# A change to a kernel

A Trainium2 kernel in Tile. Each change is traced through the code before it is run; then its result is given, and at the end why.

## The inputs

From the reference program:

~~~python
D_MODEL = 1024
BATCH = 1
SEQ = 2048
DEPTH = 1
MIX_WIDTH = D_MODEL
HEAD_DIM = 64
RWKV_WIDTH = MIX_WIDTH // 2
ATTN_WIDTH = MIX_WIDTH - RWKV_WIDTH
RWKV_HEADS = RWKV_WIDTH // HEAD_DIM
ATTN_HEADS = ATTN_WIDTH // HEAD_DIM
DECAY_LORA = 64
AAA_LORA = 64
GATE_LORA = 128
DILATED_PAIRS = ((128, 1), (512, 4), (2048, 16))
ATTN_BLOCK = 128
D_FF = -(-8 * D_MODEL // (3 * 256)) * 256
NORM_EPS = 1e-6
GN_EPS = 64e-5
RWKV_SHIFT_COLS = 3 * RWKV_WIDTH + DECAY_LORA + AAA_LORA + GATE_LORA
IN_COLS = RWKV_SHIFT_COLS + 3 * ATTN_WIDTH
kernel_name = 'hybrid_rwkv7_dilated_attn'
_first_inputs = setup_inputs
_narrow_inputs = setup_inputs
~~~

The reference program's inputs, by name, type and shape:

~~~text
x: float32 [1, 2048, 1024]
mix_norm_g: float32 [1, 1024]
w_in: float32 [1, 1024, 3328]
mu_shift: float32 [1, 1792]
decay_w0: float32 [1, 512]
decay_w2: float32 [1, 64, 512]
iclr_a0: float32 [1, 512]
iclr_a2: float32 [1, 64, 512]
gate_g2: float32 [1, 128, 512]
k_k: float32 [1, 512]
k_a: float32 [1, 512]
r_k: float32 [1, 8, 64]
ln_x_w: float32 [1, 512]
ln_x_b: float32 [1, 512]
attn_out_g: float32 [1, 512]
w_out: float32 [1, 1024, 1024]
ffn_norm_g: float32 [1, 1024]
w_gate: float32 [1, 1024, 2816]
w_up: float32 [1, 1024, 2816]
w_down: float32 [1, 2816, 1024]
final_norm_g: float32 [1024]
~~~

## The kernel

This version passes the check below. Parts that the changes do not touch are left out, as marked.

~~~python
import math
from contextlib import ExitStack
import concourse.bass as bass
import concourse.tile as tile
from concourse import mybir
from concourse.masks import make_identity
from concourse._compat import with_exitstack
F32 = mybir.dt.float32
F32R = mybir.dt.float32r
BF16 = mybir.dt.bfloat16
AF = mybir.ActivationFunctionType
ALU = mybir.AluOpType
AX = mybir.AxisListType
PSUM = bass.MemoryType.PSUM
DRAM = bass.MemoryType.DRAM
P = 128
S = 2048
D = 1024
KT = D // P
W = 512
HEADS = 8
HD = 64
TB = 512
NB = S // TB
CH = 64
NCH = TB // CH
NT = TB // P
NPAIR = W // P
D_FF = 2816
FT = D_FF // P
EPS = 1e-6
GN_EPS = 64e-5
LOGC = -0.5 * math.exp(-0.5)
SHIFT_TILES = 14
BR = ((128, 1), (512, 4), (2048, 16))
NEG = -1.0e30
def f32(ap):
    return ap.bitcast(F32)
# ... lines 39 to 66 left out
):
# ... lines 68 to 71 left out
    out2 = out[0]
    w_in2 = w_in[0]
    def dump(name, ap, idx=None):
        if name in dbg:
            dst = dbg[name] if idx is None else dbg[name][idx]
            nc.sync.dma_start(out=dst, in_=ap)
    dram = ctx.enter_context(tc.tile_pool(name="dram", bufs=1, space=DRAM))
    qT = dram.tile([W, S], F32, name="qT")
    kT = dram.tile([W, S], F32, name="kT")
    vN = dram.tile([S, HEADS, HD + 1], F32, name="vN")
    yA = dram.tile([S, W], F32, name="yA")
    cst = ctx.enter_context(tc.tile_pool(name="cst", bufs=1))
    ident = cst.tile([P, P], F32, name="ident")
    make_identity(nc, ident)
    neg_half = cst.tile([P, 16], F32, name="neg_half")
    nc.gpsimd.memset(neg_half, -0.5)
    amask = cst.tile([P, 2 * P], BF16, name="amask")
    mask4 = cst.tile([P, P // 4, 4], BF16, name="mask4")
    def build_masks():
        res = cst.tile([P, 4], F32, name="res")
        nc.vector.tensor_reduce(out=res, in_=ident.rearrange("p (a c) -> p c a", c=4), axis=AX.X, op=ALU.max)
        nc.vector.tensor_scalar(out=res, in0=res, scalar1=-1.0, scalar2=-NEG, op0=ALU.add, op1=ALU.mult)
        nc.vector.tensor_copy(out=mask4, in_=res.unsqueeze(1).to_broadcast([P, P // 4, 4]))
        nc.gpsimd.memset(amask, 0.0)
        m4 = mask4.rearrange("p a c -> p (a c)")
        for m, sign in ((amask[:, 0:P], 1), (amask[:, P:], -1), (m4, -1)):
            nc.gpsimd.affine_select(
                out=m, in_=m, pattern=[[sign, P]], base=0, channel_multiplier=-sign,
                compare_op=ALU.is_ge, fill=NEG,
            )
# ... lines 102 to 112 left out
    vec = cst.tile([P, nrow], F32, name="vec")
    col = {}
    at_ = 0
    for name, _, n in rows:
# ... lines 117 to 119 left out
    def rms_inv(pool, ss, scale, eps, who):
        n = ss.shape[-1]
        t = pool.tile([P, n], F32, name=f"{who}_t", bufs=2)
        nc.vector.tensor_scalar(out=t, in0=ss, scalar1=scale, scalar2=eps, op0=ALU.mult, op1=ALU.add)
        r = pool.tile([P, n], F32, name=f"{who}_r", bufs=2)
        nc.gpsimd.tensor_tensor(out=r, in0=t, in1=neg_half[:, :n], op=ALU.pow)
        return r
    def drive(dense, messy, done=(), hand_over=False, rest=True):
        debt, wait = 0.0, None
        for req in messy:
            if wait in done:
                wait = None
            if isinstance(req, tuple):
                while req not in done:
                    next(dense)
                debt = 0.0
                continue
            debt += req
            while debt > 0:
                cost = next(dense, None) if wait is None else 0.0
                if cost is None and hand_over:
                    return
                if isinstance(cost, tuple):
                    if cost not in done:
                        wait = cost
                    continue
                if wait or cost is None:
                    debt = 0.0
                    break
                debt -= cost
        if rest:
            for _ in dense:
                pass
    class Weights:
        def __init__(self, pool, srcs, raw_bufs, bufs):
            self.pool, self.srcs, self.raw_bufs, self.bufs = pool, srcs, raw_bufs, bufs
            self.raw, self.ready, self.loaded, self.split = [], [], 0, 0
        def load(self):
            if self.loaded < len(self.srcs):
                src = self.srcs[self.loaded]
                raw = self.pool.tile([P] + list(src.shape[1:]), F32, name="wraw", tag="wraw", bufs=self.raw_bufs)
                nc.sync.dma_start(out=raw, in_=src)
                self.raw.append(raw)
                self.loaded += 1
        def halve(self):
            if self.split < len(self.srcs):
# ... lines 166 to 168 left out
                hi = self.pool.tile(list(raw.shape), F32R, name="whi", tag="whi", bufs=self.bufs)
                nc.scalar.copy(out=hi, in_=raw)
                lo = self.pool.tile(list(raw.shape), F32R, name="wlo", tag="wlo", bufs=self.bufs)
# ... lines 172 to 174 left out
                while self.loaded < self.split + self.raw_bufs - 1 and self.loaded < len(self.srcs):
                    self.load()
        def take(self):
            while len(self.ready) < self.bufs - 1 and self.split < len(self.srcs):
                self.halve()
            return self.ready.pop(0)
    def three(ps, lhs, rhs, first, last):
        nc.tensor.matmul(ps, lhsT=lhs[0], rhs=rhs[0], start=first, stop=False)
        nc.tensor.matmul(ps, lhsT=lhs[0], rhs=rhs[1], start=False, stop=False)
        nc.tensor.matmul(ps, lhsT=lhs[1], rhs=rhs[0], start=False, stop=last)
    STEP = 0.65
    X_LEAD = 5
    EARLY = 60
    Y_LAT0 = 5.0
    Y_LAT = 8.0
    F_COST = 3.0, 1.0, 1.0, 0.0, 0.0
    A_TAIL, A_START, A_FIRST, A_REST, HOLD = 0.5, 0.6, 1.14, 2.0, 1.6
    rwkv_ctx, proj_ctx = ExitStack(), ExitStack()
    chp = rwkv_ctx.enter_context(tc.tile_pool(name="chp", bufs=1, side="right"))
    ps_c = rwkv_ctx.enter_context(tc.tile_pool(name="ps_c", bufs=2, space=PSUM, side="right"))
    ps_y = rwkv_ctx.enter_context(tc.tile_pool(name="ps_y", bufs=1, space=PSUM, side="right"))
    sp = proj_ctx.enter_context(tc.tile_pool(name="sp", bufs=1))
    ps_d = proj_ctx.enter_context(tc.tile_pool(name="ps_d", bufs=2, space=PSUM))
    ps_t = proj_ctx.enter_context(tc.tile_pool(name="ps_t", bufs=2, space=PSUM))
    mgb = sp.tile([P, D], F32, name="mgb")
    nc.scalar.dma_start(out=mgb, in_=mix_norm_g[0:1].to_broadcast([P, D]))
    ones64 = chp.tile([P, CH], F32, name="ones64")
    maskS = chp.tile([P, CH], F32, name="maskS")
    maskI = chp.tile([P, CH], F32, name="maskI")
    headsel = sp.tile([P, 2], F32, name="headsel")
    reset = sp.tile([P, TB], BF16, name="reset")
    g2 = chp.tile([P, W], F32, name="g2")
    wa2 = sp.tile([P, W], F32, name="wa2")
    lnw = chp.tile([P, W], F32, name="lnw")
    lnb = chp.tile([P, W], F32, name="lnb")
    omu = sp.tile([P, SHIFT_TILES], F32, name="omu")
    w0h = sp.tile([P, NPAIR], F32, name="w0h")
    a0h = sp.tile([P, NPAIR], F32, name="a0h")
    kkh_c = sp.tile([P, NPAIR], F32, name="kkh_c")
    kah = sp.tile([P, NPAIR], F32, name="kah")
    kam = sp.tile([P, NPAIR], F32, name="kam")
    carry = sp.tile([P, SHIFT_TILES], F32, name="carry")
    def constants():
        vrow = chp.tile([nrow, P], F32, name="vrow", tag="xs", bufs=1)
        at = 0
        for _, src, n in rows:
# ... lines 221 to 241 left out
        vps = ps_t.tile([P, 512], F32, name="vps", tag="t")
        nc.tensor.transpose(vps[:, :nrow], vrow, ident[:nrow, :nrow])
        nc.vector.tensor_copy(out=vec, in_=vps[:, :nrow])
        for o, src, mul, add in (
            (omu, "mu", -1.0, 1.0), (w0h, "w0", 0.5, 0.0), (a0h, "a0", 0.5, 0.0), (kkh_c, "kk", 0.5, 0.0),
            (kah, "ka", 0.5, 0.0), (kam, "ka", -0.5, 1.0),
        ):
            nc.vector.tensor_scalar(out=o, in0=col[src], scalar1=mul, scalar2=add, op0=ALU.mult, op1=ALU.add)
    def new_suv():
        return chp.tile([P, NPAIR, 2, HD], F32, name="suv", bufs=4)
    ORDER = [12, 0, 4, 1, 5, 2, 6, 3, 7, 8, 9, 10, 11, 13, 22, 23, 24, 25] + list(range(14, 22))
# ... lines 253 to 260 left out
    got, done = {}, set()
    def load_x(b, i):
        rows_ = slice(b * TB + i * P, b * TB + (i + 1) * P)
        if i < 2:
            xt = sp.tile([P, 2, W], F32, name="xt", bufs=2)
            nc.sync.dma_start(out=xt, in_=x2[rows_, :].rearrange("p (h c) -> p h c", h=2))
            return [xt[:, 0], xt[:, 1]]
        halves = []
        for h, tag in enumerate((("L", "tmp"), ("Pi", "ta"))[i - 2]):
            xt = sp.tile([P, W], F32, name=f"xt_{tag}", tag=tag)
            nc.sync.dma_start(out=xt, in_=x2[rows_, h * W : (h + 1) * W])
            halves.append(xt)
        return halves
    def norm_in(halves):
        junk = sp.tile([P, 2, W], BF16, name="junk", tag="rse")
        ss = sp.tile([P, 2], F32, name="ss", bufs=2)
# ... lines 277 to 279 left out
        inv = rms_inv(sp, ss[:, 0:1], 1.0 / D, EPS, "mn")
        def scale():
            for h in range(2):
                pin(nc.vector.scalar_tensor_tensor(
                    out=halves[h], in0=halves[h], scalar=inv, in1=mgb[:, h * W : (h + 1) * W],
                    op0=ALU.mult, op1=ALU.mult,
                ))
        return scale
    def dense_in():
# ... lines 289 to 293 left out
        h_hi = sp.tile([P, KT, TB], F32R, name="h_hi")
        h_lo = sp.tile([P, KT, TB], F32R, name="h_lo")
        def turn_x(i, kq):
            pt = ps_t.tile([P, 4, P], F32, name="pt", tag="t")
            for k in range(4):
                nc.tensor.transpose(pt[:, k, :], xts[i][kq][:, k * P : (k + 1) * P], ident)
            sl = (slice(None), slice(kq * 4, kq * 4 + 4), slice(i * P, (i + 1) * P))
            nc.scalar.copy(out=h_hi[sl], in_=pt)
            nc.vector.tensor_tensor(out=h_lo[sl], in0=pt, in1=f32(h_hi[sl]), op=ALU.subtract)
# ... lines 303 to 307 left out
        for b in range(nblocks):
            t0 = b * TB
            for at, ct in enumerate(ORDER):
# ... lines 311 to 315 left out
                pd = ps_d.tile([P, TB], F32, name="pd", tag="d")
# ... lines 317 to 332 left out
                if ct < SHIFT_TILES:
# ... lines 334 to 337 left out
                    m = sp.tile([P, TB + 1], F32, name="mshift", bufs=1)
                    nc.vector.tensor_copy(out=m[:, 0:1], in_=carry[:, ct : ct + 1])
                    nc.scalar.activation(out=m[:, 1:], in_=pd, func=AF.Copy, scale=col["mu"][:, ct : ct + 1])
                    o = pool.tile([P, TB], F32, name=name, bufs=bufs)
                    nc.vector.scalar_tensor_tensor(
# ... lines 343 to 345 left out
                    if ct == 12:
                        nc.scalar.activation(out=o[0:HD, :], in_=o[0:HD, :], func=AF.Tanh)
                    elif ct == 13:
                        nc.scalar.activation(out=o, in_=o, func=AF.Tanh, scale=0.5)
                        nc.vector.tensor_scalar(out=o, in0=o, scalar1=0.5, scalar2=0.5, op0=ALU.mult, op1=ALU.add)
                    got[b, ct] = o
                else:
                    o = sp.tile([P, TB], F32, name="qkv", bufs=1)
# ... lines 354 to 358 left out
                    else:
                        def turn_v(o=o, ct=ct, t0=t0):
                            pt = ps_t.tile([P, NT, P], F32, name="pv", tag="t")
                            for i in range(NT):
                                nc.tensor.transpose(pt[:, i, :], o[:, i * P : (i + 1) * P], ident)
                            o2 = sp.tile([P, NT, 2, HD + 1], F32, name="vn", bufs=1)
                            nc.gpsimd.memset(o2[:, :, :, HD : HD + 1], 1.0)
                            nc.scalar.copy(out=o2[:, :, :, 0:HD], in_=pt.rearrange("p i (h d) -> p i h d", d=HD))
                            h0 = (ct - 22) * 2
                            nc.scalar.dma_start(
                                out=vN[t0 : t0 + TB, h0 : h0 + 2, :].rearrange("(i p) h d -> p i (h d)", p=P),
                                in_=o2.rearrange("p i h d -> p i (h d)"),
                            )
                        later.append(turn_v)
                done.add((b, ct))
    def rwkv():
        suv_next = new_suv()
        nc.gpsimd.memset(suv_next[0:HD, :, 0, :], 0.0)
        nc.gpsimd.memset(suv_next[HD:P, :, 1, :], 0.0)
        for b in range(nblocks):
# ... lines 379 to 381 left out
            bon = chp.tile([P, NT, HEADS], F32, name="bon", bufs=1)
            pc = chp.tile([P, NCH, NPAIR], F32, name="pc", bufs=2)
            Wt, BKT, front = [], [], {}
            TAB = chp.tile([P, NPAIR * NCH, CH], F32, name="TAB")
            def start_pair(j):
                js = slice(j * P, (j + 1) * P)
                r, kx = got[b, j], got[b, 4 + j]
                zp = ps_t.tile([P, TB], F32, name="zp", tag="t")
                nc.tensor.matmul(zp, lhsT=wa2[0:HD, js], rhs=xwa[0:HD, :], start=True, stop=True)
                L = sp.tile([P, TB], F32, name="L")
                nc.scalar.activation(out=L, in_=zp, func=AF.Tanh, scale=0.5, bias=w0h[:, j : j + 1])
                ap_ = ps_t.tile([P, TB], F32, name="ap_", tag="t")
                nc.tensor.matmul(ap_, lhsT=wa2[HD:P, js], rhs=xwa[HD:P, :], start=True, stop=True)
                odd = j % 2
                ta = (chp if odd else sp).tile(
                    [P, TB], F32, name="ta", tag="bv" if odd else "ta", bufs=2 if odd else 1
                )
                nc.scalar.activation(out=ta, in_=ap_, func=AF.Tanh, scale=0.5, bias=a0h[:, j : j + 1])
                ksq = chp.tile([P, TB], F32, name="ksq", tag="sq")
                nc.scalar.activation(out=ksq, in_=kx, func=AF.Square, scale=col["kk"][:, j : j + 1])
                nc.vector.tensor_scalar(out=L, in0=L, scalar1=1.0, scalar2=None, op0=ALU.add)
                nc.vector.tensor_tensor_scan(out=L, data0=reset, data1=L, initial=0.0, op0=ALU.mult, op1=ALU.add)
                yield Y_SQ
                npz = ps_t.tile([P, NT, 2], F32, name="npz", tag="t")
# ... lines 406 to 409 left out
                n2 = sp.tile([P, NT, 2], F32, name="n2")
                nc.vector.tensor_scalar(out=n2, in0=npz, scalar1=1e-24, scalar2=None, op0=ALU.max)
                rs = sp.tile([P, NT, 2], F32, name="rs")
                nc.gpsimd.tensor_tensor(
                    out=rs.rearrange("p a b -> p (a b)"), in0=n2.rearrange("p a b -> p (a b)"),
                    in1=neg_half[:, : NT * 2], op=ALU.pow,
                )
                Pd = sp.tile([P, NCH, CH + 1], F32, name="Pd")
                nc.gpsimd.memset(Pd[:, :, 0:1], 1.0)
                nc.scalar.activation(
                    out=Pd[:, :, 1:], in_=L.rearrange("p (c t) -> p c t", t=CH), func=AF.Exp, scale=LOGC
                )
                Pi = (chp if odd else sp).tile([P, TB], F32, name="Pi", tag="y" if odd else "Pi", bufs=1)
                nc.scalar.activation(out=Pi, in_=L, func=AF.Exp, scale=-LOGC)
                nc.gpsimd.tensor_scalar(
                    out=pc[:, :, j : j + 1], in0=Pd[:, :, CH : CH + 1], scalar1=1.0, scalar2=None, op0=ALU.mult
                )
                yield Y_F
                rse = sp.tile([P, NT * 2, HD], F32, name="rse", tag="rse")
# ... lines 429 to 431 left out
                Wj = chp.tile([P, NCH, 5, CH], F32, name=f"W{j}")
                BK = chp.tile([P, NCH, 2, CH], F32, name="BK", tag="big4", bufs=2)
                tmp = sp.tile([P, TB], F32, name="tmp")
# ... lines 435 to 455 left out
            for j in range(NPAIR):
                rse, Pd, Pi, ta, Wj, BK, tmp = front.pop(j)
                kx = got[b, 4 + j]
                Wt.append(Wj)
                rsb = ps_t.tile([P, TB], F32, name="rsb", tag="t")
                for i in range(NT):
# ... lines 462 to 464 left out
                kkh = sp.tile([P, TB], F32, name="kkh")
# ... lines 466 to 488 left out
                bp = ps_t.tile([P, NT, 2], F32, name="bp", tag="t")
# ... lines 490 to 495 left out
                for e in range(2):
                    es = slice(e * HD, (e + 1) * HD)
                    ks = slice((1 - e) * HD, (2 - e) * HD)
                    for c0 in range(0, NCH, 4):
                        tp = ps_t.tile([P, 4, 2, CH], F32, name="tp", tag="t")
# ... lines 501 to 519 left out
                BTj = chp.tile([P, NCH, P], F32, name=f"BKT{j}")
                BKT.append(BTj)
                for c0 in range(0, NCH, 4):
                    tp = ps_t.tile([P, 4, P], F32, name="tp2", tag="t")
# ... lines 524 to 530 left out
            UT = chp.tile([P, 32, 32], F32, name="UT", tag="big4", bufs=2)
            NU = NPAIR * NCH
            nc.vector.transpose(out=UT.rearrange("p s t -> p t s"), in_=TAB[:, :, 0:32].rearrange("p u t -> p t u"))
            yield UT_WAIT
            M = chp.tile([P, 32, 32], F32, name="M", tag="big4", bufs=2)
            nc.gpsimd.memset(M, 0.0)
            nc.gpsimd.memset(M.rearrange("p a b -> p (a b)")[:, 0 : 1024 : 33], 1.0)
            for s in range(31):
                n, w = 31 - s, s + 1
                up = chp.tile([P, 256], F32, name="up", tag="xs", bufs=1)
# ... lines 541 to 549 left out
            M1 = chp.tile([P, NU, 32], F32, name="M1")
# ... lines 551 to 558 left out
            for g in range(0, NU, U2):
                qp = ps_c.tile([P, U2, 32], F32, name="qp", tag="c")
# ... lines 561 to 571 left out
            for g in range(0, NU, U2):
                mp = ps_c.tile([P, U2, 32], F32, name="mp", tag="c")
# ... lines 574 to 586 left out
            V = [got[b, 8 + j] for j in range(NPAIR)]
            suv, bvs, side = {}, {}, []
            def take_v(i):
                vp_ = ps_c.tile([P, NPAIR, 2, HD], F32, name="vp_", tag="c")
# ... lines 591 to 598 left out
                def bonus():
                    bv = chp.tile([P, HEADS, HD], F32, name="bv", bufs=2)
                    pin(nc.vector.tensor_tensor(
                        out=bv, in0=vp_.rearrange("p j e d -> p (j e) d"),
                        in1=bon[:, i, :].unsqueeze(2).to_broadcast([P, HEADS, HD]), op=ALU.mult,
                    ))
                    bvf = bv.rearrange("p h d -> p (h d)")
                    nc.gpsimd.tensor_tensor(out=bvf, in0=bvf, in1=lnb, op=ALU.add)
                    bvs[i] = bv
                return bonus
            def norm_out(i, ye, bv):
                y = chp.tile([P, HEADS, HD], F32, name="y", bufs=1)
                for e in range(2):
                    nc.scalar.copy(out=y[:, e : HEADS : 2, :], in_=ye[e])
                mean = chp.tile([P, HEADS], F32, name="mean")
# ... lines 614 to 619 left out
                sq = chp.tile([P, HEADS, HD], F32, name="sq")
                nc.scalar.activation(out=sq, in_=y, func=AF.Square)
                yield
                var = chp.tile([P, HEADS], F32, name="var")
# ... lines 624 to 634 left out
                gp = ps_c.tile([P, W], F32, name="gp", tag="c")
# ... lines 636 to 639 left out
            def aside():
                if side and next(side[0], "end") == "end":
                    side.pop(0)
            take_v(0)()
            yield CH_V
            for c in range(NCH):
# ... lines 646 to 648 left out
                if q == 0:
                    ye = [ps_y.tile([P, NPAIR, HD], F32, name=f"y{e}") for e in range(2)]
                xp = ps_c.tile([P, NPAIR, HD], F32, name="xp", tag="c")
# ... lines 652 to 657 left out
                xs = chp.tile([P, NPAIR, HD], F32, name="xs", tag="xs", bufs=1)
                with tc.high_priority(EARLY):
                    nc.scalar.copy(out=xs, in_=xp)
                s0p = chp.tile([P, NPAIR, HD], F32, name="s0p")
                for e in range(2):
# ... lines 663 to 667 left out
                    for j in range(NPAIR):
                        nc.tensor.matmul(
                            ye[e][qs, j, :], lhsT=Wt[j][es, c, 4, :], rhs=now[es, j, e, :],
                            start=(j == 0), stop=False, skip_group_check=True,
                        )
                aside()
                yield CH_X
                up_ = ps_c.tile([P, NPAIR, HD], F32, name="up_", tag="c")
# ... lines 676 to 687 left out
                s_ps = ps_c.tile([P, NPAIR, HD], F32, name="s_ps", tag="c")
# ... lines 689 to 694 left out
                st = chp.tile([P, NPAIR, HD], F32, name="st")
# ... lines 696 to 708 left out
                for e in range(2):
                    for j in range(NPAIR):
                        nc.tensor.matmul(
                            ye[e][qs, j, :], lhsT=Wt[j][:, c, 2 * e + 1, :], rhs=now[:, j, e, :],
                            start=False, stop=True, skip_group_check=True,
                        )
                if bonus:
                    bonus()
                if q == 1:
                    side.append(norm_out(i, ye, bvs.pop(i)))
                aside()
                yield CH_S
# ... lines 721 to 723 left out
    UT_WAIT, INV_STEP, MERGE_WAIT, CH_STEP = 2.0, 0.9, 2.0, 1.3
    CH_V, CH_X, CH_U, CH_S, MERGE_STEP = 3.0, 1.3, 1.6, 1.3, 1.3
    Y_XWA, Y_KX, Y_SQ, Y_F, Y_G, Y_A, Y_C, Y_L, Y_T = 1.5, 2.0, 1.9, 3.0, 2.4, 1.5, 2.2, 6.0, 0.8
    heads_a = rwkv()
    drive(dense_in(), heads_a, done, hand_over=True)
    proj_ctx.close()
    OW = HD + 2
    OA = HD + 1
    R3 = BR[2][1]
    yB = dram.tile([S, W], F32, name="yB")
    x1p = dram.tile([S, D], F32, name="x1p")
    o2D = dram.tile([S, HEADS, OW], F32, name="o2D")
    o3A = dram.tile([TB, HEADS, OW], F32, name="o3A")
    o3B = dram.tile([S - TB, HEADS, OW], F32, name="o3B")
    ap = ctx.enter_context(tc.tile_pool(name="ap", bufs=1, reuse_waits="tile"))
    ps_s = ctx.enter_context(tc.tile_pool(name="ps_s", bufs=2, space=PSUM, reuse_waits="tile"))
    ps_p = ctx.enter_context(tc.tile_pool(name="ps_p", bufs=1, space=PSUM, reuse_waits="tile"))
    ps_o = ctx.enter_context(tc.tile_pool(name="ps_o", bufs=1, space=PSUM, reuse_waits="tile"))
    aog = ap.tile([P, W], F32, name="aog")
    nc.scalar.dma_start(out=aog, in_=attn_out_g[0:1].to_broadcast([P, W]))
    def split_q(hi, raw):
        nc.scalar.copy(out=hi, in_=raw)
        nc.vector.tensor_tensor(out=hi[HD:P], in0=raw[HD:P], in1=f32(hi[HD:P]), op=ALU.subtract)
    def split_k(hi, lo, raw):
        nc.scalar.copy(out=hi, in_=raw)
        nc.vector.tensor_tensor(out=lo, in0=raw, in1=f32(hi), op=ALU.subtract)
    def load_dup(dst, src):
        nc.sync.dma_start(out=dst[0:HD], in_=src)
        nc.sync.dma_start(out=dst[HD:P], in_=src)
    def chain_(*gens):
        for g in gens:
            yield from g
    class Unit:
        def __init__(self, group, nk, jobs, after=None):
            self.group, self.nk, self.jobs, self.after = group, nk, jobs, after
            self.n = len(group)
        def scores(self):
            n, nk = self.n, self.nk
            self.mxs = [ap.tile([P, n, 1], F32, name=f"mx{n}", tag="mxs", bufs=8) for _ in self.jobs]
            self.prs = [ap.tile([P, n, nk], F32, name=f"pr{nk}", tag="pr", bufs=5) for _ in self.jobs]
            ps = ps_s.tile([P, n, nk], F32, name="s_att", tag="s")
            for g, (q, kh, kl) in enumerate(self.group):
                nc.tensor.matmul(ps[:, g, :], lhsT=q, rhs=kh, start=True, stop=False)
                nc.tensor.matmul(ps[:, g, :], lhsT=q, rhs=kl, start=False, stop=True)
            for (mask, _, _), pr, mx in zip(self.jobs, self.prs, self.mxs):
                for g in range(n):
                    nc.vector.tensor_tensor_reduce(
                        out=pr[:, g, :], in0=ps[:, g, :], in1=mask, scale=-0.125, scalar=-NEG,
                        op0=ALU.add, op1=ALU.min, accum_out=mx[:, g],
                    )
                for g in range(n):
                    nc.scalar.activation(out=pr[:, g, :], in_=pr[:, g, :], func=AF.Exp, scale=-1.0, bias=mx[:, g])
        def turned(self, j):
            n, kbs, pr = self.n, self.nk // P, self.prs[j]
            pt = ps_p.tile([P, n, kbs, P], F32, name="pt_att", tag="p")
            for g in range(n):
                for kb in range(kbs):
                    nc.tensor.transpose(pt[:, g, kb, :], pr[:, g, kb * P : (kb + 1) * P], ident)
            pts = ap.tile([P, n, kbs, P], F32, name="pts", tag="pts", bufs=2)
            cp = (nc.scalar.copy, nc.vector.tensor_copy)[turns[0] % 2]
            turns[0] += 1
            cp(out=pts, in_=pt)
            return self, j, pts
        def values(self, j, pts):
            n, kbs = self.n, self.nk // P
            _, vb, o = self.jobs[j]
            po = ps_o.tile([P, n, OA], F32, name="po", tag="o")
# ... lines 791 to 798 left out
            nc.gpsimd.tensor_copy(out=o[:, :, OA:OW], in_=self.mxs[j])
            if self.after and j == len(self.jobs) - 1:
                self.after()
            yield ATT
    turns = [0]
    def flow(units, ahead=2):
        waiting, ready = [], []
        def last():
            v = ready.pop(0)
            yield from v[0].values(*v[1:])
        def one():
            u = waiting.pop(0)
            if isinstance(u, tuple):
                if ready:
                    yield from last()
                done.add(u)
                return
            for j in range(len(u.jobs)):
                now = u.turned(j)
                yield ATT
                if ready:
                    yield from last()
                ready.append(now)
        for u in units:
            if callable(u):
                for step in u():
                    if waiting and step is not False:
                        yield from one()
                continue
# ... lines 828 to 830 left out
            if not isinstance(u, tuple):
                u.scores()
                yield ATT
            waiting.append(u)
            if len(waiting) > ahead:
                yield from one()
            for g in list(sides):
                cost = next(g, None)
                if cost is None:
                    sides.remove(g)
                elif cost:
                    yield cost
        while waiting:
            yield from one()
        while ready:
            yield from last()
        for g in sides:
            yield from g
    oo1s = {}
    oo2 = ap.tile([P, NT, HEADS, OW], F32, name="oo2")
    NK = R3 * P
    q_all = ap.tile([P, NK], F32R, name="q_all")
    k_all = ap.tile([P, 2, NK], F32R, name="k_all")
    rk_all = ap.tile([P, 2 * TB], F32, name="rk_all")
    sides, spare = [], []
    def heads_of(head, prep, second, after):
        for h in range(HEADS):
            nxt = None
            if h + 1 < HEADS:
                second[h + 1] = h % 2 == 0 and bool(spare)
                nxt = prep(h + 1)
            elif after:
                nxt = after()
                next(nxt)
# ... lines 865 to 868 left out
            if nxt and beside:
                if nxt in sides:
                    sides.remove(nxt)
                for _ in nxt:
                    pass
            elif nxt:
                yield lambda nxt=nxt: nxt
    def attention(b):
# ... lines 877 to 879 left out
        nb = 2 if b else 1
        n1, n2 = TB + lead, TB + back
        vs, raws, cur, second = {}, {}, {}, {0: False}
        def out1():
            if b > 1:
                return oo1s[1]
            if b not in oo1s:
                oo1s[b] = ap.tile([P, NT, HEADS, OW], F32, name="oo1", tag="oo1", bufs=1)
            return oo1s[b]
        def load_v(hp):
            h2 = slice(hp * 2, hp * 2 + 2)
            vv = ap.tile([P, 13, 2, OA], F32, name="vv", tag="v", bufs=2)
            v1 = vv[:, 0 : NT + 1]
            nc.sync.dma_start(
                out=v1[:, 1 - lead // P :], in_=vN[t0 - lead : t0 + TB, h2, :].rearrange("(n i) h d -> i n h d", i=P)
            )
            v2 = vv[:, NT + 1 :].rearrange("p (n r) h d -> p n r h d", n=2)
            for nn in range(1 - back // TB, 2):
                r0 = t0 + (nn - 1) * TB
                nc.sync.dma_start(out=v2[:, nn], in_=vN[r0 : r0 + TB, h2, :].rearrange("(i r) h d -> i r h d", r=4))
            vs[hp] = v1, v2
        def load_qk(h):
            hs = slice(h * HD, (h + 1) * HD)
            rq = ap.tile([P, TB], F32, name="rq", tag="rq", bufs=2)
            load_dup(rq, qT[hs, t0 : t0 + TB])
            load_dup(rk_all[:, TB - back :], kT[hs, t0 - back : t0 + TB])
            raws[h] = rq
        def prep(h):
            rq = raws.pop(h)
            if second[h]:
                kh, kl = spare[0][:, 0, 0 : n1 + n2], spare[0][:, 1, 0 : n1 + n2]
            else:
                kh, kl = k_all[:, 0, 0 : n1 + n2], k_all[:, 1, 0 : n1 + n2]
            if second[h] and not b:
                qq = spare[0].rearrange("p a n -> p (a n)")[:, n1 + n2 : n1 + n2 + 2 * TB]
            else:
                qq = q_all[:, (h % 2) * 2 * TB : (h % 2 + 1) * 2 * TB]
# ... lines 917 to 928 left out
            yield 0.0
            yield False
            if h % 2 and h + 1 < HEADS:
                load_v((h + 1) // 2)
            yield False
        def head(h):
            q1, kh1, kl1, q2, kh2, kl2 = cur.pop(h)
            v1, v2 = vs[h // 2]
            hl = h % 2
            for m0, m1 in ((0, 1), (1, 3), (3, 4)) if b == 0 else ((0, 2), (2, 4)):
                two = b > 0 or m0 > 0
                nk = 2 * P if two else P
                group, vb = [], []
                for m in range(m0, m1):
                    ks = slice(lead + m * P - nk + P, lead + (m + 1) * P)
                    group.append((q1[:, m * P : (m + 1) * P], kh1[:, ks], kl1[:, ks]))
                    vb.append([v1[:, n, hl, :] for n in range(m if two else m + 1, m + 2)])
                yield Unit(group, nk, [(amask[:, 2 * P - nk :], vb, out1()[:, m0:m1, h, :])])
            def keep_pair():
                h2 = slice(h - 1, h + 1)
                nc.scalar.dma_start(
                    out=o2D[t0 : t0 + TB, h2].rearrange("(i r) h w -> i r h w", r=4), in_=oo2[:, :, h2]
                )
                if b or h + 1 < HEADS:
                    sides.append(combine(b, h // 2))
            if b == 0:
                o3 = ap.tile([P, NT, OW], F32, name="o3a", bufs=2)
                vb = [[v2[:, 1, r, hl, :]] for r in range(4)]
                def keep():
                    nc.scalar.dma_start(out=o3A[:, h, :].rearrange("(i r) w -> i r w", r=4), in_=o3)
                    if hl:
                        keep_pair()
# ... lines 961 to 973 left out
        def first():
            load_qk(0)
            load_v(0)
            yield 0.0
            yield from prep(0)
        return first, lambda after: heads_of(head, prep, second, after)
    def branch3():
        qs, ks, v3s, cur, second, q2nd = [], [], {}, {}, {0: False}, {}
        qtodo = [(h, b) for h in range(HEADS) for b in range(NB)]
        ktodo = list(qtodo)
        n = TB // R3
        o3 = oo2.rearrange("p a h w -> p (a h w)").rearrange("p (r h w) -> p r h w", r=R3, h=2)
        def load_q():
            if qtodo:
                h, b = qtodo.pop(0)
                rq = ap.tile([P, TB], F32, name="rq3", tag="rq", bufs=2)
                load_dup(rq, qT[h * HD : (h + 1) * HD, b * TB : (b + 1) * TB])
                qs.append(rq)
        def load_k():
            if ktodo:
                h, b = ktodo.pop(0)
                rk = rk_all[:, (b % 2) * TB : (b % 2 + 1) * TB]
                load_dup(rk, kT[h * HD : (h + 1) * HD, b * TB : (b + 1) * TB])
                ks.append(rk)
        def load_v3(hp):
            v3s[hp] = ap.tile([P, R3, 2, OA], F32, name="v3", tag="v", bufs=2)
            nc.sync.dma_start(
                out=v3s[hp], in_=vN[:, hp * 2 : hp * 2 + 2, :].rearrange("(i r) h d -> i r h d", r=R3)
            )
        def prep(h):
            kk = (spare[0] if second[h] else k_all).rearrange("p a (r i) -> p a r i", r=R3)
            for b in range(NB):
                ns = slice(b * n, (b + 1) * n)
                split_k(kk[:, 0, :, ns], kk[:, 1, :, ns], ks.pop(0).rearrange("p (i r) -> p r i", r=R3))
# ... lines 1008 to 1010 left out
            if h == 3:
                yield ("comb", 0)
                q2nd[0] = ap.tile([P, NK], F32R, name="q2nd", tag="oo1", bufs=1)
                done.add(("gb",))
            q3 = (q2nd[0] if second[h] else q_all).rearrange("p (r i) -> p r i", r=R3)
            for b in range(NB):
                split_q(q3[:, :, b * n : (b + 1) * n], qs.pop(0).rearrange("p (i r) -> p r i", r=R3))
                load_q()
# ... lines 1019 to 1027 left out
            def keep():
                i0 = TB // R3
                nc.scalar.dma_start(
                    out=o3B[:, h - 1 : h + 1, :].rearrange("(i r) h w -> i r h w", r=R3), in_=o3[i0:]
                )
# ... lines 1033 to 1039 left out
        def first():
            q2nd[0] = fp.tile([P, NK], F32R, name="q1st", tag="gb", bufs=1)
            for _ in range(2):
                load_q()
                load_k()
            load_v3(0)
            yield 0.0
            yield from prep(0)
        return first, lambda after: heads_of(head, prep, second, after)
    def heads_b():
        nonlocal ATT
        parts = attention(0), branch3(), attention(1), attention(2), attention(3)
        for _, cost in zip(parts[0][0](), F_COST):
            yield cost
        for n, (_, units) in enumerate(parts):
            yield from units(parts[n + 1][0] if n + 1 < len(parts) else None)
            if n == 0:
                yield ("att", 0)
                ATT = A_FIRST
            if n == 2:
                spare.clear()
                ATT = A_REST
    def combine(b, hp, cost=None, gap=1):
# ... lines 1063 to 1066 left out
        c2 = ap.tile([P, NT, 2, OW], F32, name="c2", bufs=1)
        nc.sync.dma_start(out=c2, in_=o2D[ts_, hs].rearrange("(i p) h w -> p i h w", p=P))
        c3 = ap.tile([P, NT, 2, OW], F32, name="c3", bufs=1)
        src = o3A[:, hs] if b == 0 else o3B[(b - 1) * TB : b * TB, hs]
        nc.sync.dma_start(out=c3, in_=src.rearrange("(i p) h w -> p i h w", p=P))
        for _ in range(gap + 1):
            yield cost or ATT
        parts = (o1, c2, c3)
        mx = ap.tile([P, NT, 2], F32, name="mx")
        pin(nc.vector.tensor_tensor(out=mx, in0=o1[:, :, :, OA], in1=c2[:, :, :, OA], op=ALU.min))
        pin(nc.vector.tensor_tensor(out=mx, in0=mx, in1=c3[:, :, :, OA], op=ALU.min))
        ew = ap.tile([P, 3, NT, 2], F32, name="ew")
        for k in range(3):
            nc.vector.tensor_tensor(out=ew[:, k], in0=parts[k][:, :, :, OA], in1=mx, op=ALU.subtract)
        pin(nc.scalar.activation(out=ew, in_=ew, func=AF.Exp, scale=-1.0))
        yield cost or ATT
        for k in (2, 1, 0):
# ... lines 1084 to 1091 left out
        nsq = c3[:, :, :, 0:HD]
        nc.scalar.activation(out=nsq, in_=o1[:, :, :, 0:HD], func=AF.Square)
        yield cost or ATT
        ssq = ap.tile([P, NT, 2], F32, name="ssq")
        nc.vector.tensor_reduce(out=ssq, in_=nsq, axis=AX.X, op=ALU.add)
        nc.vector.tensor_scalar(out=ssq, in0=ssq, scalar1=1.0 / HD, scalar2=None, op0=ALU.mult)
        d2 = ap.tile([P, NT, 2], F32, name="d2")
        nc.vector.tensor_tensor(out=d2, in0=o1[:, :, :, HD], in1=o1[:, :, :, HD], op=ALU.mult)
        nc.vector.scalar_tensor_tensor(out=d2, in0=d2, scalar=EPS, in1=ssq, op0=ALU.mult, op1=ALU.add)
        flat = "p i h -> p (i h)"
        nc.gpsimd.tensor_tensor(
            out=ssq.rearrange(flat), in0=d2.rearrange(flat), in1=neg_half[:, : NT * 2], op=ALU.pow
        )
        yield cost or ATT
# ... lines 1106 to 1117 left out
        if hp == NPAIR - 1:
            done.add(("comb", b))
        yield cost or ATT
    ATT = A_TAIL
    attn = flow(heads_b())
    drive(attn, heads_a, done, hand_over=True, rest=False)
    for _ in heads_a:
        pass
    rwkv_ctx.close()
    fp = ctx.enter_context(tc.tile_pool(name="fp", bufs=1, side="right", reuse_waits="tile"))
    ps_f = ctx.enter_context(tc.tile_pool(name="ps_f", bufs=4, space=PSUM, side="right", reuse_waits="tile"))
    WIDE = "a_lo", 6
    spare.append(fp.tile([P, 2, R3 * P], F32R, name="k2nd", tag="x1", bufs=2))
    CHUNKS = ((0, 6), (6, 12), (12, 17), (17, 22))
    LO, HI = range(0, 4), range(4, 8)
    def piece_k(src, fs, half):
        return src[half * 512 : (half + 1) * 512, fs].rearrange("(k p) n -> p k n", p=P)
    srcs = []
    def list_out(ks):
        for dh in range(2):
            for k in ks:
                srcs.append(w_out[0][k * P : (k + 1) * P, dh * 512 : (dh + 1) * 512])
    def list_down(f0, f1, dh):
        for f in range(f0, f1):
            srcs.append(w_down[0][f * P : (f + 1) * P, dh * 512 : (dh + 1) * 512])
    for _ in range(NB):
        list_out(LO)
    list_out(HI)
    for b in range(NB):
        for c, (f0, f1) in enumerate(CHUNKS):
            for f in range(f0, f1):
                for src in (w_gate[0], w_up[0]):
                    for half in range(2):
                        srcs.append(piece_k(src, slice(f * P, (f + 1) * P), half))
            list_down(f0, f1, 0)
            if c == len(CHUNKS) - 1 and b + 1 < NB:
                list_out(HI)
            list_down(f0, f1, 1)
    wf = Weights(fp, srcs, 2, 3)
    def new_h():
        return (
            fp.tile([P, KT, TB], F32R, name="fh_hi", bufs=1),
            fp.tile([P, KT, TB], F32R, name="fh_lo", bufs=1),
        )
    def turn_half(src, h, i, kq, free=False):
        pt = (ps_f.tile([P, 4, P], F32, name="ptf", tag="f") if free
              else ps_s.tile([P, 4, P], F32, name="ptf", tag="s"))
        for k in range(4):
            nc.tensor.transpose(pt[:, k, :], src[:, k * P : (k + 1) * P], ident)
        sl = (slice(None), slice(kq * 4, kq * 4 + 4), slice(i * P, (i + 1) * P))
        nc.scalar.copy(out=h[0][sl], in_=pt)
        nc.vector.tensor_tensor(out=h[1][sl], in0=pt, in1=f32(h[0][sl]), op=ALU.subtract)
    def take_y(b, src, kq, y, hold, ring=("yt", 2), lat=5.0, free=False):
        tag, bufs = ring
        loaded = []
        ahead = 1 if bufs == 2 else NT
        for n in range(NT + ahead):
            if n < NT:
                yt = fp.tile([P, W], F32, name="yt", tag=tag, bufs=bufs)
                nc.sync.dma_start(out=yt, in_=src[b * TB + n * P : b * TB + (n + 1) * P])
                loaded.append(yt)
            if n == ahead - 1:
                yield lat
# ... lines 1181 to 1183 left out
    def new_x1(b, src):
        x1 = fp.tile([P, NT, D], F32, name="x1", bufs=2)
        for i in range(NT):
            nc.sync.dma_start(out=x1[:, i], in_=src[b * TB + i * P : b * TB + (i + 1) * P, :])
        return x1
    def out_proj(x1, y, ks):
        for dh in range(2):
            ds_ = slice(dh * 512, (dh + 1) * 512)
            acc = [ps_f.tile([P, 512], F32, name="acc", tag="f") for _ in range(NT)]
            for n, k in enumerate(ks):
                wh = wf.take()
                for i in range(NT):
                    ts = slice(i * P, (i + 1) * P)
                    three(acc[i], (y[0][:, k, ts], y[1][:, k, ts]), wh, n == 0, n == len(ks) - 1)
                    yield STEP
            for i in range(NT):
                nc.vector.tensor_tensor(out=x1[:, i, ds_], in0=x1[:, i, ds_], in1=acc[i], op=ALU.add)
    def normed(x1, b, h, hold):
        loaded = []
        for i in range(NT + 1):
            if i < NT:
                junk = fp.tile([P, D], BF16, name="fjunk", tag="th", bufs=1)
                ss = fp.tile([P, 1], F32, name="fss", bufs=2)
                nc.scalar.activation(out=junk, in_=x1[:, i], func=AF.Square, accum_out=ss)
                inv = rms_inv(fp, ss, 1.0 / D, EPS, "fn")
            for kq in range(2):
                if loaded:
                    turn_half(*loaded.pop(0))
                if i < NT:
                    cs = slice(kq * W, (kq + 1) * W)
                    ht = fp.tile([P, W], F32, name="ht", tag="yt", bufs=2)
                    nc.vector.scalar_tensor_tensor(
                        out=ht, in0=x1[:, i, cs], scalar=inv, in1=gb[0][:, 0, cs], op0=ALU.mult, op1=ALU.mult
                    )
                    loaded.append((ht, h, i, kq))
                yield hold
            if i < NT:
                dump("x1", x1[:, i], slice(b * TB + i * P, b * TB + (i + 1) * P))
    def gate_up(h, f, act):
        pg = ps_f.tile([P, TB], F32, name="pg", tag="f")
        pu = ps_f.tile([P, TB], F32, name="pu", tag="f")
        for ps in (pg, pu):
            for half in range(2):
                wh = wf.take()
                for k in range(4):
                    kk = half * 4 + k
                    three(ps, (wh[0][:, k, :], wh[1][:, k, :]), (h[0][:, kk, :], h[1][:, kk, :]), kk == 0, kk == KT - 1)
                    yield STEP
        th = fp.tile([P, TB], F32, name="th", tag="th", bufs=1)
        nc.scalar.activation(out=th, in_=pg, func=AF.Tanh, scale=0.5)
        nc.vector.scalar_tensor_tensor(out=th, in0=th, scalar=1.0, in1=pg, op0=ALU.add, op1=ALU.mult)
        nc.vector.scalar_tensor_tensor(out=th, in0=th, scalar=0.5, in1=pu, op0=ALU.mult, op1=ALU.mult)
        a_hi = fp.tile([P, TB], F32R, name="a_hi", bufs=6)
        nc.scalar.copy(out=a_hi, in_=th)
        a_lo = fp.tile([P, TB], F32R, name="a_lo", bufs=6)
        nc.vector.tensor_tensor(out=a_lo, in0=th, in1=f32(a_hi), op=ALU.subtract)
        act.append((a_hi, a_lo))
    def down(x1, act, dh):
        ds_ = slice(dh * 512, (dh + 1) * 512)
        acc = [ps_f.tile([P, 512], F32, name="acc", tag="f") for _ in range(NT)]
        for n, a in enumerate(act):
            wh = wf.take()
            for i in range(NT):
                ts = slice(i * P, (i + 1) * P)
                three(acc[i], (a[0][:, ts], a[1][:, ts]), wh, n == 0, n == len(act) - 1)
                yield STEP
        for i in range(NT):
            nc.vector.tensor_tensor(out=x1[:, i, ds_], in0=x1[:, i, ds_], in1=acc[i], op=ALU.add)
    def finish(x1, b):
        for i in range(NT):
            junk = fp.tile([P, D], BF16, name="fjunk", tag="th", bufs=1)
            ss = fp.tile([P, 1], F32, name="fss", bufs=2)
            nc.scalar.activation(out=junk, in_=x1[:, i], func=AF.Square, accum_out=ss)
            inv = rms_inv(fp, ss, 1.0 / D, EPS, "ln")
            nc.vector.scalar_tensor_tensor(out=x1[:, i], in0=x1[:, i], scalar=inv, in1=gb[0][:, 1], op0=ALU.mult, op1=ALU.mult)
            nc.sync.dma_start(out=out2[b * TB + i * P : b * TB + (i + 1) * P, :], in_=x1[:, i])
            yield 0.0
    x1s, hs_, gb = {}, {}, []
    def mix(main, side, every, lead=0):
        n = -lead
        for cost in main:
            yield cost
            n += 1
            if n > 0 and n % every == 0:
                extra = next(side, None)
                if extra is not None:
                    yield extra
        for cost in side:
            yield cost or 0.1
    def reach(mark):
        while mark not in done:
            yield 0.0
    def put_by(b, y, ks, mark=None):
        for dh in range(2):
            ds_ = slice(dh * 512, (dh + 1) * 512)
            xts = []
            for i in range(NT):
                xt = fp.tile([P, W], F32, name="xh", tag="a_hi", bufs=6)
                nc.sync.dma_start(out=xt, in_=x2[b * TB + i * P : b * TB + (i + 1) * P, ds_])
                xts.append(xt)
            acc = [ps_f.tile([P, 512], F32, name="acc", tag="f") for _ in range(NT)]
            for n, k in enumerate(ks):
                wh = wf.take()
                for i in range(NT):
                    ts = slice(i * P, (i + 1) * P)
                    three(acc[i], (y[0][:, k, ts], y[1][:, k, ts]), wh, n == 0, n == len(ks) - 1)
                    yield STEP
            for i, xt in enumerate(xts):
                nc.vector.tensor_tensor(out=xt, in0=xt, in1=acc[i], op=ALU.add)
                nc.gpsimd.dma_start(out=x1p[b * TB + i * P : b * TB + (i + 1) * P, ds_], in_=xt)
        done.add(mark)
    def start(y):
        wf.load()
        yield from take_y(0, yA, 0, y, 0.6, WIDE, Y_LAT0, True)
        x1s[0] = new_x1(0, x2)
        yield from mix(out_proj(x1s[0], y, LO), take_y(1, yA, 1, y, 0.6, WIDE), 3)
        yield from mix(put_by(1, y, HI), take_y(2, yA, 0, y, 0.6, WIDE), 3)
    def start_b(y):
        side = chain_(
            take_y(3, yA, 1, y, 0.6, WIDE), reach(("att", 0)), combine(0, NPAIR - 1, 0.2, 6), reach("low"),
            take_y(0, yB, 0, y, 0.6, WIDE, Y_LAT),
        )
        yield from mix(chain_(put_by(2, y, LO, "low"), put_by(3, y, HI)), side, 2)
        yield ("gb",)
        gb.append(fp.tile([P, 2, D], F32, name="gb", tag="gb", bufs=1))
        nc.sync.dma_start(out=gb[0][:, 0], in_=ffn_norm_g[0:1].to_broadcast([P, D]))
        nc.sync.dma_start(out=gb[0][:, 1], in_=final_norm_g.unsqueeze(0).to_broadcast([P, D]))
        yield from out_proj(x1s[0], y, LO)
        hs_[0] = new_h()
        yield from normed(x1s[0], 0, hs_[0], HOLD)
    def chunks(b, last):
        x1 = x1s[b]
        fin = finish(x1s[b - 1], b - 1) if b and not last else iter(())
        for c in (len(CHUNKS) - 1,) if last else range(len(CHUNKS) - 1):
            f0, f1 = CHUNKS[c]
            act = []
            for f in range(f0, f1):
                yield from mix(gate_up(hs_[b], f, act), fin, 8)
            nb = b + 1
            if last and nb < NB:
                y = new_h()
                yield ("comb", nb)
                x1s[nb] = new_x1(nb, x1p)
                yield from mix(down(x1, act, 0), take_y(nb, yB, 0, y, 0.4), 3)
                yield from out_proj(x1s[nb], y, LO)
                hs_[nb] = new_h()
                yield from mix(down(x1, act, 1), normed(x1s[nb], nb, hs_[nb], 0.4), 1, 8)
            else:
                yield from down(x1, act, 0)
                yield from down(x1, act, 1)
    def end():
        yield from finish(x1s[NB - 1], NB - 1)
    ATT = A_START
    y01 = new_h()
    dense = [start(y01), start_b(y01)]
    for b in range(NB):
        dense += [chunks(b, False), chunks(b, True)]
    drive(chain_(*dense, end()), attn, done)
_INS = ["x", "mix_norm_g", "w_in", "mu_shift", "decay_w0", "decay_w2", "iclr_a0", "iclr_a2", "gate_g2",
        "k_k", "k_a", "r_k", "ln_x_w", "ln_x_b", "attn_out_g", "w_out", "ffn_norm_g", "w_gate", "w_up",
        "w_down", "final_norm_g"]
_OUTS = [((1, 2048, 1024), "float32")]
def kernel(**inputs):
    import numpy as _np
    import concourse.bacc as _bacc
    import concourse.tile as _tile
    from concourse import mybir as _mybir
    from concourse.bass_utils import run_bass_kernel_spmd as _run
    nc = _bacc.Bacc("TRN2", target_bir_lowering=False, num_devices=1)
    arrays, args = {}, []
    for name in _INS:
        a = _np.ascontiguousarray(inputs[name])
        arrays[f"in_{name}_dram"] = a
        args.append(nc.dram_tensor(f"in_{name}_dram", a.shape, _mybir.dt.from_np(a.dtype), kind="ExternalInput").ap())
    for i, (shape, dtype) in enumerate(_OUTS):
        dt = _mybir.dt.from_np(_np.dtype(dtype))
        args.append(nc.dram_tensor(f"out_{i}_dram", shape, dt, kind="ExternalOutput").ap())
    with _tile.TileContext(nc) as tc:
        tile_hybrid_layer(tc, *args)
    r = _run(nc, [arrays], core_ids=[0])
    return r.results[0]["out_0_dram"]
~~~

## The check

Each version is built for the chip and then run in the instruction-level simulator with its race detector on. The run must end, and the outputs must be finite and agree with the reference within bounds. A version can fail by a data race, a semaphore race, a deadlock, NaN or inf, wrong values, a read of memory that it has not written, or a refusal by the build. The simulator fills memory that was never written with NaN and refuses most reads of bytes that still belong to an earlier tile. Tile gives a tile its slot at its first write; tiles of one tag take their slots in the order in which the code first writes them, while other ready work may be reordered; a deadlock over slots is found when the kernel is built. The race detector takes semaphore waits and drains, with what follows from them, as order. Queue order serves between TensorE's matmuls and transposes, except in the row-tile case below; on another engine it does not order a compute instruction's write after an earlier compute instruction's read, whatever the distance. It also counts as data races, when nothing orders them, two engines on one PSUM bank and 32-partition quadrant, reads included; two matmuls from different row tiles of one tiling mode into one bank and quadrant; and two Pool instructions in which different Q7 cores both read or both write the same 16 partitions, the cores being counted from each operand's start partition. A wait on an engine's compute instruction covers its earlier compute instructions. Most reads of SBUF or PSUM bytes last written under another tensor's name are refused, padding included.

## Change 1, to the kernel above

~~~diff
--- before.py
+++ after.py
@@ -1258,7 +1258,51 @@
             nc.vector.scalar_tensor_tensor(out=x1[:, i], in0=x1[:, i], scalar=inv, in1=gb[0][:, 1], op0=ALU.mult, op1=ALU.mult)
             nc.sync.dma_start(out=out2[b * TB + i * P : b * TB + (i + 1) * P, :], in_=x1[:, i])
             yield 0.0
-    x1s, hs_, gb = {}, {}, []
+    def first_half(x1):
+        ss0.append(fp.tile([P, NT], F32, name="ss0"))
+        for i in range(NT):
+            junk = fp.tile([P, W], BF16, name="fjunk", tag="th", bufs=1)
+            x0 = x1[:, i, 0:W]
+            nc.scalar.activation(out=junk, in_=x0, func=AF.Square, accum_out=ss0[0][:, i : i + 1])
+            nc.gpsimd.tensor_tensor(out=x0, in0=x0, in1=gb[0][:, 1, 0:W], op=ALU.mult)
+            yield 0.0
+        nc.vector.tensor_scalar(
+            out=ss0[0], in0=ss0[0], scalar1=1.0 / D, scalar2=EPS, op0=ALU.mult, op1=ALU.add
+        )
+        yield 0.0
+    def down_last(x1, act, b):
+        acc = [ps_f.tile([P, 512], F32, name="acc", tag="f") for _ in range(NT)]
+        n2 = len(act) - 2
+        for n, a in enumerate(act[:n2]):
+            wh = wf.take()
+            for i in range(NT):
+                ts = slice(i * P, (i + 1) * P)
+                three(acc[i], (a[0][:, ts], a[1][:, ts]), wh, n == 0, False)
+                yield STEP
+        two = [(a, wf.take()) for a in act[n2:]]
+        for i in range(NT):
+            ts = slice(i * P, (i + 1) * P)
+            for n, (a, wh) in enumerate(two):
+                three(acc[i], (a[0][:, ts], a[1][:, ts]), wh, False, n == 1)
+                yield STEP
+            rows_ = slice(b * TB + i * P, b * TB + (i + 1) * P)
+            x0, xh = x1[:, i, 0:W], x1[:, i, W:]
+            nc.vector.tensor_tensor(out=xh, in0=xh, in1=acc[i], op=ALU.add)
+            junk = fp.tile([P, W], BF16, name="fjunk", tag="th", bufs=1)
+            ss = fp.tile([P, 1], F32, name="fss", bufs=2)
+            nc.scalar.activation(out=junk, in_=xh, func=AF.Square, accum_out=ss)
+            inv = fp.tile([P, 1], F32, name="inv", bufs=2)
+            nc.vector.tensor_scalar(
+                out=inv, in0=ss, scalar1=1.0 / D, scalar2=ss0[0][:, i : i + 1], op0=ALU.mult, op1=ALU.add
+            )
+            nc.gpsimd.tensor_tensor(out=inv, in0=inv, in1=neg_half[:, 0:1], op=ALU.pow)
+            nc.scalar.mul(x0, x0, inv)
+            nc.sync.dma_start(out=out2[rows_, 0:W], in_=x0)
+            nc.vector.scalar_tensor_tensor(
+                out=xh, in0=xh, scalar=inv, in1=gb[0][:, 1, W:], op0=ALU.mult, op1=ALU.mult
+            )
+            nc.sync.dma_start(out=out2[rows_, W:], in_=xh)
+    x1s, hs_, gb, ss0 = {}, {}, [], []
     def mix(main, side, every, lead=0):
         n = -lead
         for cost in main:
@@ -1328,17 +1372,18 @@
                 yield from out_proj(x1s[nb], y, LO)
                 hs_[nb] = new_h()
                 yield from mix(down(x1, act, 1), normed(x1s[nb], nb, hs_[nb], 0.4), 1, 8)
+            elif last:
+                yield from down(x1, act, 0)
+                yield from mix(down_last(x1, act, b), first_half(x1), 6)
             else:
                 yield from down(x1, act, 0)
                 yield from down(x1, act, 1)
-    def end():
-        yield from finish(x1s[NB - 1], NB - 1)
     ATT = A_START
     y01 = new_h()
     dense = [start(y01), start_b(y01)]
     for b in range(NB):
         dense += [chunks(b, False), chunks(b, True)]
-    drive(chain_(*dense, end()), attn, done)
+    drive(chain_(*dense), attn, done)
 _INS = ["x", "mix_norm_g", "w_in", "mu_shift", "decay_w0", "decay_w2", "iclr_a0", "iclr_a2", "gate_g2",
         "k_k", "k_a", "r_k", "ln_x_w", "ln_x_b", "attn_out_g", "w_out", "ffn_norm_g", "w_gate", "w_up",
         "w_down", "final_norm_g"]
~~~

### Trace

1. The diff, in order.
 - `first_half(x1)`: new tile `ss0` ([P, 4] F32, pool `fp`). Per row tile i, ScalarE writes the square-sum of `x1[:, i, 0:W]` into `ss0` column i (junk in tag `th`). Pool multiplies that half by `gb[0][:, 1, 0:W]`. At the end one VectorE `tensor_scalar` turns all four columns into sum/D + EPS.
 - `down_last(x1, act, b)`: four `acc` banks (tag `f`), and the last two weights held together in `two`. Each i has an epilogue: add into `xh`, `fss`, new `inv` (bufs=2), `pow`, `scalar.mul`, two output DMAs.
 - List `ss0` is added beside `gb`.
 - `chunks`: a new branch `elif last` runs `down(x1, act, 0)`, then `mix(down_last(...), first_half(x1), 6)`.
 - `end()` and its call are removed.

2. Who reaches the new branch? In `chunks(b, True)`, `if last and nb < NB` takes b = 0, 1, 2. Only b = 3 reaches `elif last`. `finish` for blocks 0 to 2 still runs as `fin` in `chunks(b, False)` for b = 1 to 3. Block 3 loses `finish` from `end()` and gets its output from `down_last`: rows 1536 + 128i, columns 0:512 and 512:1024. All of `out2` has a writer.

3. Weights. Does holding two taken tiles exceed the ring of three? `CHUNKS[3]` is (17, 22), so `act` has 5 entries and n2 = 3. Number the last five sources a to e. The take of c leaves `ready` = [d]. The take of d halves e, whose `whi`/`wlo` slot was b's, and b's matmuls are already written in the code. The take of e finds `split == len(srcs)` and pops e. Live in `two` are d and e, two slots of three. No further halve follows, so no slot is waited on in a circle. The order of sources is that of `list_down(f0, f1, 1)`: f = 17 to 21. Closed.

4. PSUM accumulation. `acc[i]` gets `start=True` only at n = 0 of the first loop, and `stop` at n == 1 of the second, for the last `three`. Each [P, 512] F32 tile is 2 KiB, a whole bank, so the four groups never share a bank; the Trainium skill says a starting matmul clears written-bits over its own bank and quadrants, which here touches one group only. The VectorE add reads `acc[i]` after that group's last matmul, while TensorE goes on in `acc[i+1]`, another bank. Closed.

5. Operands. The Pool `tensor_tensor` mult has both inputs and output in SBUF. `inv` by `pow` with `neg_half[:, 0:1]` has the form already used by `rms_inv`. `tensor_scalar` takes an immediate and one [P, 1] F32 SBUF operand; the skill's rule on equal dtypes concerns two pointer scalars, and both values are fp32 here anyway. `nc.scalar.mul(x0, x0, inv)` uses a per-partition scale, which ScalarE accepts as an operand. `junk` is [P, 512] BF16, 1 KiB, in tag `th`, whose slot already holds 2 KiB. Growth is 16 bytes for `ss0` and two small `inv` slots, before padding; too small to sum.

6. Now the interleave. `mix` begins with `n = -lead` = 0. It yields the main's cost, raises n, and calls `next(side)` when `n % 6 == 0`, before resuming main. How many yields does `down_last` give? The first loop gives 3 acts x 4 = 12; the second gives 4 tiles x 2 = 8; 20 in all. `three` is no generator and adds none. The side is called at n = 6, 12 and 18, three times.

7. How many calls does `first_half` need? Its first call allocates `ss0` and does i = 0. The calls after do i = 1, 2, 3, and the fifth does the `tensor_scalar`. So five are needed, and only three occur while main is alive; the others fall in `for cost in side`, after main is exhausted.

8. The trips by hand.
 - n = 6: column 0 written, `x1[:, 0, 0:W]` scaled by the norm gain.
 - n = 12: column 1.
 - Yields 13, 14: tile 0's last matmuls. The epilogue for i = 0 reads `ss0[0][:, 0:1]`, written at n = 6, but still a raw sum: neither divided by D nor given EPS.
 - Yields 15, 16: epilogue i = 1 reads column 1, raw as well.
 - Yields 17, 18: at n = 18 the side does i = 2, then main resumes with epilogue i = 2, which reads column 2, raw.
 - Yields 19, 20: n = 20 is no multiple of 6. Epilogue i = 3 is written out; it reads `ss0[0][:, 3:4]`.
 - Main ends. Then the side writes column 3, multiplies `x1[:, 3, 0:W]`, and only then runs the `tensor_scalar`.

9. Could anything write column 3 earlier? The tile `ss0` is allocated once, in `first_half`. Its writers are the four `accum_out` instructions, one column each, and the final `tensor_scalar`. None touches column 3 before epilogue i = 3 in the code's order. Can the scheduler repair this by moving the ScalarE write ahead? Tile derives dependencies from the traced order: the read comes first, so the later write becomes a write-after-read and must follow. `first_half` for i = 3 also rewrites `x1[:, 3, 0:W]`'s neighbourhood after `scalar.mul` and the DMA have used it, held back the same way. The read therefore meets unwritten bytes on every schedule. `fp` is on the right side, where `chp` stood before `rwkv_ctx.close()`; the bytes are either never written (NaN) or last written under a `chp` name (refused). Both are a read of memory that this tile has not written.

10. The other consequence. For i = 0 to 2, `inv` is computed from ss/D + raw sum instead of ss/D + sum/D + EPS. The raw sum is 1024 times too large against its share, so rows 1536 to 1919 come out far too small: finite but wrong. For i = 3 the left half would also go out without its gain factor. These would be seen only at the comparison at the end.

11. Does `drive` change the order? It calls `next(dense)` one step at a time and finally `for _ in dense`; the order inside the `mix` stays. The hidden lines of `flow` and others concern attention and do not alter these counts.

12. Weighing. Ring, banks, operands and output coverage close. Three faults follow from 20 main yields against `every` = 6: the read of column 3 before any write, certain on every schedule and met while running, and the unscaled sums and tile 3's missing gain factor, met only when outputs are compared. If the unwritten bytes were simply carried on, NaN would appear from the same read. The forecast is a failure by a read of `ss0` bytes not yet written.

Verdict before the run: it reads memory that it has not written, or goes out of bounds (chance of passing: 2 in 100).

### Result

The version read memory that it had not written, or went out of bounds.

~~~text
RuntimeError: Attempt to read data for sbuf tensor ss0_28524 (id: 4475) accessed memory that's potentially conflicting with
  - gn_t_10506 (line 122, id: 1578)
~~~

## Trying a fix

Steps 7 to 9 found it: `ss0_28524` (id 4475) is read at column 3 before any write, over bytes of `gn_t_10506` (line 122, id 1578). All five `first_half` steps must precede the resume after yield 14; only the `6` in `mix` has to change.

~~~diff
--- before.py
+++ after.py
@@ -1375,5 +1375,5 @@
             elif last:
                 yield from down(x1, act, 0)
-                yield from mix(down_last(x1, act, b), first_half(x1), 6)
+                yield from mix(down_last(x1, act, b), first_half(x1), 2)
             else:
                 yield from down(x1, act, 0)
~~~

The side is called at n = 2, 4, 6, 8 and 10, so all four columns, the four gain multiplies and the `tensor_scalar` are written before epilogue 0, which follows yield 14. This also mends the raw sums and the missing gain. Space, weights and banks are unchanged. The remaining risk is a fault in the new epilogue that the early stop hid, such as an operand form or a bound; its code reads as sound. Chance of passing: 91 in 100.

The patched version passed the check.

The run confirms that the version with `2` passes every part of the check, output comparison included; the patched version was not run on a chip. The patch cures the fault, since the sums now exist, scaled, before their readers. It gives up only the wider spacing of the side steps: they end at n = 10. By the count, `every` at 1 would serve as well, with the last call at n = 5; no run tested that.

## Why change 1 failed

The rule is the check's own: a version fails if it reads memory that it has not written, and most reads of bytes that still belong to an earlier tile are refused, this one included. Tile takes its dependencies from the traced order, so a write traced after the read is held behind it and cannot supply it. Before the change, `finish` traced the full square-sum, `rms_inv` and the scaling of a row tile in one step, so no interleave could part the write from its reader.

A chip would be harmed too (not run): tile 3 would use stale bytes, and tiles 0 to 2 would add a raw sum, 1024 times its share, to `inv`.

The trace in hindsight. Step 8 decided it, on the counts of steps 6 and 7; these three steps hold. Step 12's aside, that NaN would appear if the bytes were carried on, does not fit the message, since bytes left by `gn_t` would give stale values. Step 9 left open whether the bytes were "never written (NaN) or last written under a `chp` name (refused)". The message settles this as another tile's bytes; that this tile comes from `norm_out` in `chp` is likely, since those lines are left out. The second fault of step 10, unscaled sums in tiles 0 to 2, is not shown by the failing run, which stopped before the outputs were compared. The patched version lacks it, because its `tensor_scalar` is traced at n = 10, ahead of every epilogue.

To carry over. When a side generator that produces values is interleaved with the generator that consumes them, count the main's yields and the side's required calls, and check for each consumer that the last call it needs falls before it. A closing rescale counts as such a call for every consumer of the rescaled values; here that puts all five calls before epilogue 0.
